# A change to a kernel

A Trainium2 kernel in raw Bass. Each change is traced through the code before it is run; then its result is given, and at the end why.

## The inputs

From the reference program:

~~~python
D_MODEL = 1024
BATCH = 1
SEQ = 256
DEPTH = 2
A_HEADS = 16
A_KV_HEADS = 4
A_HEAD_DIM = 64
A_REP = A_HEADS // A_KV_HEADS
IDX_HEADS = 8
IDX_DIM = 64
IDX_TOPK_MAX = 256
Q_BLOCK = 128
A_Q = A_HEADS * A_HEAD_DIM
A_KV = A_KV_HEADS * A_HEAD_DIM
A_IN = A_Q + 2 * A_KV + IDX_HEADS * IDX_DIM + IDX_DIM + IDX_HEADS
A_SPLITS = (A_Q, A_Q + A_KV, A_Q + 2 * A_KV, A_Q + 2 * A_KV + IDX_HEADS * IDX_DIM,
            A_Q + 2 * A_KV + IDX_HEADS * IDX_DIM + IDX_DIM)
B_HEADS = 4
B_DK = D_MODEL // 2 // B_HEADS
B_DV = D_MODEL // B_HEADS
B_GATE_RANK = 16
B_GATE_TAU = 16.0
B_CHUNK = 64
B_QK = B_HEADS * B_DK
B_V = B_HEADS * B_DV
B_IN = 2 * B_QK + 2 * B_V + B_GATE_RANK
B_SPLITS = (B_QK, 2 * B_QK, 2 * B_QK + B_V, 2 * B_QK + 2 * B_V)
D_FF = 4 * D_MODEL
ROPE_THETA = 500000.0
ROT_DIM = A_HEAD_DIM // 4
LN_EPS = 1e-5
RMS_EPS = 1e-6
DN_ALPHA = (2 * DEPTH) ** 0.25
DN_BETA = (8 * DEPTH) ** -0.25
N_A_LAYERS = (DEPTH + 1) // 2
N_B_LAYERS = DEPTH // 2
DEPTH_2 = 1
def setup_inputs(seed=0):
    out = dict(first_inputs(seed))
    for name, value in second_inputs(seed + 1).items():
        if name != "x":
            out[name + "_2"] = value
    return out
def setup_inputs(seed=0):
    import zlib
    import numpy as np
    out = dict(_drawn_inputs(seed))
    spreads = {}
    factors = {'b_b_a': 4.426,
     'b_g_norm': 8.0,
     'b_fgt_2': 32.856,
     'lam_q1_2': 4.431,
     'lam_k1_2': 3.186,
     'lam_k2_2': 2.822,
     'diff_norm_2': 2.768,
     'b_glu_2': 7.302,
     'conv_dw_b_2': 3.971,
     'conv_ln_g_2': 2.797,
     'conv_ln_b_2': 8.0,
     'b_gate_2': 8.0,
     'ffn_dw_b_2': 3.892}
    for name, (base, spread) in spreads.items():
        noise = np.random.default_rng([zlib.crc32(name.encode()), seed]).standard_normal(out[name].shape)
        drawn = base * np.exp(spread * noise) if base else spread * noise
        out[name] = __import__('jax').numpy.asarray(drawn.astype(out[name].dtype))
    for name, factor in factors.items():
        out[name] = (out[name] * factor).astype(out[name].dtype)
    return out
~~~

## The kernel

This version passes the check below. Parts that the changes do not touch are left out, as marked.

~~~python
import numpy as np
import concourse.bass as bass
from concourse import mybir
from concourse.alu_op_type import AluOpType as ALU
from contextlib import ExitStack
P = 128
S = 256
D = 1024
DB = D // P
RING = 4
UT = 16
UW = UT * P
AHEAD = 3
NEG = -1.0e30
TAKEN = -3.0e38
TOPK = min(256, S // 4)
ALPHA = 4 ** 0.25
# ... lines 18 to 24 stand in the diff
           ("conv_dw_b_2", 4), ("conv_ln_g_2", 4), ("conv_ln_b_2", 4), ("b_gate_2", 32), ("ffn_dw_b_2", 44),
           ("conv_dw_2", 4 * CONV_K), ("sc_w_2", 12), ("ffn_dw_2", 3 * 44)]
COL = {}
# ... lines 28 to 45 stand in the diff
    job, last, n = {}, {}, [0]
    def add(name, i=0, unit=None, banks=1):
        job[name, i] = n[0]
        n[0] += banks
        if unit:
            last[U0[unit] + i] = n[0] - 1
    def units(name, count, banks=1):
        for i in range(count):
            add(name, i, name, banks)
# ... lines 55 to 66 left out
    for layer in range(2):
        for half in range(2):
            units(f"up{layer}{half}", 8); units(f"dn{layer}{half}", 8)
        norm(f"ln{2 * layer + 1}", True)
        if layer == 0:
# ... lines 72 to 82 left out
            add("gla_sq", 0); add("gla_sq", 1)
            units("go", 4); norm("ln2", True)
# ... lines 85 to 91 stand in the diff
    units("br0", 2, 2); units("gate1", 4); units("br1", 2, 2)
# ... lines 93 to 100 stand in the diff
CONSTS = [("ident", P), ("ones", S), ("causal", S), ("chunk", S), ("perm", P), ("level", 7 * 64), ("scan", S),
          ("inv", 1), ("rot", 1), ("norot", 1), ("ln_eps", 1), ("rms_eps", 1), ("one", 1), ("zero", 1)]
CC = {}
for _name, _n in CONSTS:
# ... lines 105 to 124 left out
        half = 32 >> l
# ... lines 126 to 138 left out
def build(nc, units_d, x_d, mem_d, pos_d, vec_d, const_d, narrow_a_d, narrow_b_d, narrow_f_d, w_a2_d, b_fgt_d, lam_d, out_d):
# ... lines 140 to 143 left out
    with ctx:
        def sem(name):
            return ctx.enter_context(nc.semaphore(name))
        def sbuf(name, shape, dt=f32, where=ctx):
            return where.enter_context(nc.sbuf_tensor(name, shape, dt))
        raw = [sbuf(f"raw{i}", [P, UW]) for i in range(RING)]
        whi = [sbuf(f"whi{i}", [P, UW], f32r) for i in range(RING)]
        wlo = [sbuf(f"wlo{i}", [P, UW], f32r) for i in range(RING)]
# ... lines 152 to 160 left out
        def const(name, a=0, b=None):
            n = dict(CONSTS)[name]
            return consts[:, CC[name] + a:CC[name] + (n if b is None else b)]
# ... lines 164 to 170 stand in the diff
        rsum = sbuf("rsum", [P, 2, 2])
        rinv = sbuf("rinv", [P, 2])
# ... lines 173 to 182 left out
        fh, fl, relu0, relu1, sqr0, sqr1 = stage(
            ("fh", [P, 16, S], f32r), ("fl", [P, 16, S], f32r), ("relu0", [P, 2, S]), ("relu1", [P, 2, S]),
            ("sqr0", [P, 2, S]), ("sqr1", [P, 2, S]))
# ... lines 186 to 197 left out
        akT = gate[:, 0:4, :]
        av_tok = gate[:, 4:8, :].rearrange("p (t a) s -> p t (a s)", t=2)
        mtmp = [mtmp0, mtmp1]
# ... lines 201 to 207 stand in the diff
        att = [ctx.enter_context(nc.psum_tensor(f"att{i}", [P, 512], f32)) for i in range(4)]
        raw_full = [sem(f"raw_full{i}") for i in range(RING)]
        hi_ready = sem("hi_ready")
        lo_ready = sem("lo_ready")
        job_done = sem("job_done")
        evac = [sem(f"evac{i}") for i in range(RING)]
# ... lines 214 to 220 left out
        lg_ready, neg_ready, exp_done, p_ready = sem("lg_ready"), sem("neg_ready"), sem("exp_done"), sem("p_ready")
        pT_psum, pT_sb, pv_psum, o_done = sem("pT_psum"), sem("pT_sb"), sem("pv_psum"), sem("o_done")
        centered, squared, sq_used, normed = sem("centered"), sem("squared"), sem("sq_used"), sem("normed")
        relu_done, sqr_done, fhi, flo = sem("relu_done"), sem("sqr_done"), sem("fhi"), sem("flo")
# ... lines 225 to 231 left out
        ff_conv, ff_tanh, ff_y, ff_hi, ff_lo = sem("ff_conv"), sem("ff_tanh"), sem("ff_y"), sem("ff_hi"), sem("ff_lo")
# ... lines 233 to 247 left out
        def per(n, g, step):
            return n if g is None else n + g * step
        def evacuated(eng, j, g=None):
            eng.wait_ge(evac[j % RING], per(j // RING + 1, g, 1))
        def filled(eng, j, g=None):
            eng.wait_ge(job_done, per(j + 1, g, RING))
        class Chain:
            def __init__(self, eng, s):
                self.eng, self.sem, self.n, self.g, self.step = eng, s, 0, None, 0
            def link(self, ins):
                ins.then_inc(self.sem, 1)
                self.n += 1
                self.eng.wait_ge(self.sem, per(self.n, self.g, self.step))
            def enter(self, g, step):
                self.g, self.step, self.first = g, step, self.n
# ... lines 263 to 323 stand in the diff
            def bank(j, g=None):
                if j >= RING:
                    evacuated(pe, j - RING, g)
                return lin[j % RING]
            def three(out, w, a, first, last):
                mm(out, w[0], a[0], start=first, stop=False)
                mm(out, w[0], a[1], start=False, stop=False)
                return mm(out, w[1], a[0], start=False, stop=last)
            def tile(u, i, n=1):
                return (whi[u % RING][:, i * P:(i + n) * P], wlo[u % RING][:, i * P:(i + n) * P])
            def arrived(u, g=None):
                pe.wait_ge(lo_ready, per(u + 1, g, RING))
            def unit_up(u, j, g=None):
                arrived(u, g)
                o = bank(j, g)
                for m in range(2):
# ... lines 340 to 350 stand in the diff
                o = bank(j)
                for t in range(2):
                    for k in range(DB):
                        at = slice(t * P, (t + 1) * P)
                        last = three(o[:, t, :], (xh[:, k, at], xl[:, k, at]), tile(u, 2 * k, 2), k == 0, k == DB - 1)
                last.then_inc(job_done, 1)
            def unit_wide(u, j, a):
                arrived(u)
                for b in range(2):
                    o = bank(j + b)
                    for m in range(2):
                        for k in range(4):
# ... lines 363 to 370 stand in the diff
            def mean_sum(name, j, src, blocks, ready):
                o = bank(j)
# ... lines 373 to 375 left out
                last.then_inc(job_done, 1)
            def square_sum(name, j, blocks=DB):
                o = bank(j)
                for c in range(blocks // 2):
                    pe.wait_ge(squared, squares_before(name) + c + 1)
                    for i in range(2):
# ... lines 382 to 430 stand in the diff
                    att_logits(u0 + s)
                if 2 <= s < n + 2:
                    att_transpose(u0 + s - 2)
                if 3 <= s < n + 3:
                    att_values(u0 + s - 3)
# ... lines 436 to 438 left out
            ups("iq")
# ... lines 440 to 442 left out
            last.then_inc(job_done, 1)
# ... lines 444 to 478 left out
            ups("ao")
# ... lines 480 to 483 left out
            def mlp(layer):
                have(f"mlp{layer}")
                for half in range(2):
                    up, dn = f"up{layer}{half}", f"dn{layer}{half}"
# ... lines 488 to 497 stand in the diff
            pe.wait_ge(gla_loaded, 32)
            ups("gq")
            ups("gk")
# ... lines 501 to 503 left out
            last.then_inc(job_done, 1)
            evacuated(pe, JOB["alow", 0])
            for i in range(2):
# ... lines 507 to 510 left out
                last.then_inc(job_done, 1)
# ... lines 512 to 570 left out
            ups("go")
# ... lines 572 to 629 left out
            ups("xk")
# ... lines 631 to 634 left out
            ups("xq")
# ... lines 636 to 655 stand in the diff
            f = nc.scalar.activation
# ... lines 657 to 659 left out
                return t[:, 2 * c:2 * c + 2, :]
# ... lines 661 to 676 stand in the diff
                j = JOB[name, i]
                f(dst, lin[j % RING][:], ACT.Copy, scale=scale).then_inc(evac[j % RING], 1)
            def split(event, src, ready, n=4):
                for c in range(n):
                    ready(c)
                    f(two(xh, c), two(src, c), ACT.Copy).then_inc(split_hi, 1)
            def squares(name, src, ready, n=4):
                for c in range(n):
                    ready(c)
                    if c >= 2:
                        act.wait_ge(sq_used, used_before(name) + c - 1)
                    f(pr[c % 2][:], two(src, c), ACT.Square).then_inc(squared, 1)
            def deviation(j, width, eps):
                filled(act, j)
                f(std[:], lin[j % RING][:, 0, :], ACT.Sqrt, scale=1.0 / width, bias=eps).then_inc(evac[j % RING], 1)
            def is_normed(name):
                return lambda c: act.wait_ge(normed, NORMED[name] + c + 1)
            def layer_norm(name, event):
                squares(name, z, lambda c: act.wait_ge(centered, CENTERED[name] + c + 1))
# ... lines 696 to 698 left out
            def att_exp(u):
# ... lines 700 to 719 stand in the diff
                if 2 <= s < n + 2:
                    att_transposed(u0 + s - 2)
                if 3 <= s < n + 3:
                    att_result(u0 + s - 3)
# ... lines 724 to 727 left out
            split("x", h, lambda c: act.wait_ge(x_loaded, 16))
# ... lines 729 to 918 left out
            squares("mem", memT, lambda c: act.wait_ge(mem_loaded, 16))
# ... lines 920 to 929 left out
            copy("xv", 1, xv_tok[:, :, S:2 * S])
# ... lines 931 to 939 stand in the diff
                filled(act, j)
                f(two(z, c), lin[j % RING][:], ACT.Copy).then_inc(evac[j % RING], 1)
            squares("post_x", z, lambda c: evacuated(act, JOB["xo", 0] + c))
            deviation(JOB["post_x_sq", 0], D, eps_rms)
# ... lines 944 to 972 stand in the diff
            v = nc.vector
# ... lines 974 to 979 left out
            def psum(j, g=None):
                filled(dve, j, g)
                return lin[j % RING]
            def read_out(ins, j):
                ins.then_inc(evac[j % RING], 1)
            def low(event, src, c):
                dve.wait_ge(split_hi, SPLIT[event] + c + 1)
                v.tensor_tensor(two(xl, c), two(src, c), two(xh, c).bitcast(f32), ALU.subtract).then_inc(split_lo, 1)
# ... lines 988 to 1022 left out
                    v.tensor_tensor(two(h, c), two(h, c), two(z, c), ALU.add).then_inc(normed, 1)
            def residual(name, n, g=None, i=0, blocks=2):
# ... lines 1025 to 1061 stand in the diff
                    att_neg(u0 + s)
                if 1 <= s < n + 1:
                    att_scale(u0 + s - 1)
# ... lines 1065 to 1120 left out
                link(v.tensor_tensor(selbias[:, t, 0:w], selbias[:, t, 0:w], const("causal", P * (1 - t), S), ALU.add))
# ... lines 1122 to 1358 left out
            for c in range(2):
                link(v.tensor_tensor(two(conv, c), two(conv, c), over(rstd), ALU.mult))
                for b in (2 * c, 2 * c + 1):
                    ins = v.tensor_scalar(conv[:, b, :], conv[:, b, :], vcol("conv_ln_g_2", b), vcol("conv_ln_b_2", b), ALU.mult, ALU.add)
                ins.then_inc(conv_normed, 1)
# ... lines 1364 to 1370 left out
            for c in range(4):
                low("out", z, c)
# ... lines 1373 to 1418 stand in the diff
    for pair in blocks:
        cols = np.concatenate([np.arange(c, c + P) for c in pair])
        kb = w.shape[0] // P
        out.append(w[:, cols].reshape(kb, P, len(pair), P).transpose(1, 2, 0, 3).reshape(P, -1))
    return out
# ... lines 1424 to 1429 left out
def tiles_down(w):
    return tiles_up(w, [(i * P,) for i in range(8)])
def weight_units(i):
    a, b, w2, br = i["a_w_in"][0], i["b_w_in"][0], i["w_in_2"][0], i["w_branch_2"][0]
    wg, up, dn = i["w_gate_2"][0], i["w_up_2"][0], i["w_down_2"][0]
    g = {"iq": tiles_up(a, pairs(1536, 4)), "k": tiles_up(a, pairs(1024, 2)), "v": tiles_tok(a, 1280, 1),
         "q": tiles_up(a, pairs(0, 8)), "ao": tiles_up(i["a_w_o"][0], pairs(0, 8)),
         "gq": tiles_up(b, pairs(0, 4)), "gk": tiles_up(b, pairs(512, 4)), "gv": tiles_tok(b, 1024, 4),
         "gr": tiles_up(b, pairs(2048, 8)), "go": tiles_up(i["b_w_o"][0], pairs(0, 8)),
         "aq": tiles_up(w2, pairs(0, 4)), "ak": tiles_up(w2, pairs(512, 4)), "av": tiles_tok(w2, 1024, 2),
         "fq": tiles_up(w2, pairs(1536, 4)), "fk": tiles_up(w2, pairs(2048, 4)), "fv": tiles_tok(w2, 2560, 2)}
# ... lines 1441 to 1444 left out
    for layer in range(2):
        for half in range(2):
# ... lines 1447 to 1452 left out
    g["xq"] = tiles_up(i["w_xq_2"][0], pairs(0, 4))
# ... lines 1454 to 1469 stand in the diff
    import concourse.bacc as bacc
# ... lines 1471 to 1495 left out
~~~

## The check

Each version is built for the chip and then run in the instruction-level simulator with its race detector on. The run must end, and the outputs must be finite and agree with the reference within bounds. A version can fail by a data race, a semaphore race, a deadlock, NaN or inf, wrong values, a read of memory that it has not written, or a refusal by the build. The simulator fills memory that was never written with NaN and refuses most reads of bytes that still belong to an earlier tile. The race detector takes semaphore waits and drains, with what follows from them, as order. Queue order serves between TensorE's matmuls and transposes, except in the row-tile case below; on another engine it does not order a compute instruction's write after an earlier compute instruction's read, whatever the distance. It also counts as data races, when nothing orders them, two engines on one PSUM bank and 32-partition quadrant, reads included; two matmuls from different row tiles of one tiling mode into one bank and quadrant; and two Pool instructions in which different Q7 cores both read or both write the same 16 partitions, the cores being counted from each operand's start partition. A wait on an engine's compute instruction covers its earlier compute instructions. Most reads of SBUF or PSUM bytes last written under another tensor's name are refused, padding included.

## Change 1, to the kernel above

~~~diff
--- before.py
+++ after.py
@@ -18,7 +18,6 @@
 CONV_K = 31
 CPAD = CONV_K - 1
 FB = 22
-FH = FB // 2
 VECTORS = [("ln_mix_g", 16), ("ln_mix_b", 16), ("ln_mlp_g", 16), ("ln_mlp_b", 16), ("b_b_a", 4), ("b_g_norm", 2),
            ("norm_mix_pre_2", 8), ("norm_mix_post_2", 8), ("norm_x_pre_2", 8), ("norm_x_post_2", 8),
            ("norm_mem_2", 8), ("norm_ffn_pre_2", 8), ("norm_ffn_post_2", 8), ("diff_norm_2", 1), ("b_glu_2", 8),
@@ -28,18 +27,19 @@
 for _name, _n in VECTORS:
     COL[_name] = sum(n for m, n in VECTORS[:len(COL)])
 NV = sum(n for _, n in VECTORS)
-UNITS = [("iq", 2, 16), ("k", 1, 16), ("v", 1, 16), ("q", 4, 16), ("ao", 4, 16),
-         ("up00", 8, 16), ("dn00", 8, 16), ("up01", 8, 16), ("dn01", 8, 16),
-         ("gq", 2, 16), ("gk", 2, 16), ("gv", 4, 16), ("gr", 4, 16), ("go", 4, 16),
-         ("up10", 8, 16), ("dn10", 8, 16), ("up11", 8, 16), ("dn11", 8, 16),
-         ("aq", 2, 16), ("ak", 2, 16), ("av", 2, 16), ("fq", 2, 16), ("fk", 2, 16), ("fv", 2, 16),
-         ("c", 4, 16), ("s", 6, 16), ("gate0", 4, 16), ("br0", 2, 16), ("gate1", 4, 16), ("br1", 2, 16),
-         ("gate3", 4, 16), ("br3", 2, 16), ("gate2", 4, 16), ("br2", 2, 16), ("out", 4, 16),
-         ("xk", 2, 16), ("xv", 2, 16), ("xq", 2, 16), ("xo", 2, 16),
-         ("fu0", FH, 16), ("fd0", 8, FH), ("fu1", FH, 16), ("fd1", 8, FH)]
+UNITS = [("iq", 2), ("k", 1), ("v", 1), ("q", 4), ("ao", 4),
+         ("up00", 8), ("dn00", 8), ("up01", 8), ("dn01", 8),
+         ("gq", 2), ("gk", 2), ("gv", 4), ("gr", 4), ("go", 4),
+         ("up10", 8), ("dn10", 8), ("up11", 8), ("dn11", 8),
+         ("aq", 2), ("ak", 2), ("av", 2), ("fq", 2), ("fk", 2), ("fv", 2),
+         ("c", 4), ("s", 6), ("gate0", 4), ("br0", 2), ("gate1", 4), ("br1", 2),
+         ("gate3", 4), ("br3", 2), ("gate2", 4), ("br2", 2), ("out", 4),
+         ("xk", 2), ("xv", 2), ("xq", 2), ("xo", 2),
+         ("fu", FB), ("fd", DB * FB // UT)]
+COUNT = dict(UNITS)
 U0 = {}
 NU = 0
-for _name, _n, _t in UNITS:
+for _name, _n in UNITS:
     U0[_name] = NU
     NU += _n
 def plan():
@@ -85,7 +85,7 @@
     add("pre_mix_sq")
     add("fg")
     for name in ("aq", "ak", "av", "fq", "fk", "fv", "c", "s"):
-        units(name, dict((a, b) for a, b, _ in UNITS)[name])
+        units(name, COUNT[name])
     add("gate0", 0, "gate0"); add("ya_sq", 0); add("ya_sq", 1)
     for i in range(1, 4):
         add("gate0", i, "gate0")
@@ -93,8 +93,11 @@
     units("gate3", 4); units("br3", 2, 2); add("conv_mean"); add("conv_sq"); units("gate2", 4); units("br2", 2, 2)
     units("out", 4); add("mem_sq"); add("post_mix_sq"); units("xk", 2); add("xv", 0, "xv"); add("pre_x_sq")
     add("xv", 1, "xv"); units("xq", 2); units("xo", 2, 2); add("post_x_sq"); add("pre_ffn_sq")
-    for half in range(2):
-        units(f"fu{half}", FH); units(f"fd{half}", 8)
+    units("fu", FB)
+    for i in range(DB):
+        add("fd", i)
+    for u in range(COUNT["fd"]):
+        last[U0["fd"] + u] = job["fd", (UT * u + UT - 1) // FB]
     add("post_ffn_sq")
     return job, last
 JOB, LAST = plan()
@@ -164,7 +167,7 @@
         def vcol(name, i=0):
             return vec[:, COL[name] + i:COL[name] + i + 1]
         ident, ones = const("ident"), const("ones", 0, P)
-        lg = sbuf("lg", [P, 2, S])
+        lg = [sbuf(f"lg{i}", [P, 2, S]) for i in range(2)]
         pr = [sbuf(f"pr{i}", [P, 2, S]) for i in range(2)]
         pT = [sbuf(f"pT{i}", [P, 4, P]) for i in range(2)]
         nmax = sbuf("nmax", [P, 2, 2])
@@ -201,7 +204,7 @@
         memT, xkT, xv_tok, xqT = stage(
             ("memT", [P, DB, S]), ("xkT", [P, 4, S]), ("xv_tok", [P, 2, 512]), ("xqT", [P, 4, S]))
         gh, gl, fpad0, fpad1, fconv, fth, fy = stage(
-            ("gh", [P, FH, S], f32r), ("gl", [P, FH, S], f32r), ("fpad0", [P, 2, 2 + S]), ("fpad1", [P, 2, 2 + S]),
+            ("gh", [P, FB, S], f32r), ("gl", [P, FB, S], f32r), ("fpad0", [P, 2, 2 + S]), ("fpad1", [P, 2, 2 + S]),
             ("fconv", [P, 2, 2, S]), ("fth", [P, 2, S]), ("fy", [P, 2, S]))
         fpad = [fpad0, fpad1]
         lin = [ctx.enter_context(nc.psum_tensor(f"lin{i}", [P, 2, S], f32)) for i in range(RING)]
@@ -263,61 +266,57 @@
             def leave(self, times):
                 assert self.n - self.first == self.step, (self.n - self.first, self.step)
                 self.n, self.g = self.first + times * self.step, None
-        UNITS_ATT = [("A", j, t) for j in range(8) for t in range(2)] + [("D", j, t) for j in range(4) for t in range(2)] \
-            + [("F", j, t) for j in range(4) for t in range(2)] + [("X", j, t) for j in range(4) for t in range(2)]
+        UNITS_ATT = [("A", i, None) for i in range(16)] + [("D", j, t) for j in range(4) for t in range(2)] \
+            + [("F", i, None) for i in range(8)] + [("X", j, None) for j in range(4)]
         ATT0 = {k: [u[0] for u in UNITS_ATT].index(k) for k in "ADFX"}
-        def att_keys(u):
-            k, j, t = UNITS_ATT[u]
-            return S if k == "X" else P * (t + 1)
-        def att_mats(u):
-            return 1 if UNITS_ATT[u][0] == "X" else 2
+        def att_keys(u, m):
+            k, i, t = UNITS_ATT[u]
+            return {"X": S, "D": P * ((t or 0) + 1)}.get(k, P * (m + 1))
+        def att_blocks(u):
+            return [(m, b) for m in range(1 if UNITS_ATT[u][0] == "D" else 2) for b in range(att_keys(u, m) // P)]
+        def att_rows(u):
+            k, i, t = UNITS_ATT[u]
+            return slice(64 * (i % 2), 64 * (i % 2) + 64) if k in "AF" else slice(0, P)
+        def att_cols(u):
+            k, i, t = UNITS_ATT[u]
+            return slice(P * t, P * t + P) if k == "D" else slice(0, S)
         def att_out(u):
-            k, j, t = UNITS_ATT[u]
-            return {"A": qT, "D": aqT, "F": fqT, "X": xqT}[k][:, j, t * P:(t + 1) * P]
+            k, i, t = UNITS_ATT[u]
+            return {"A": qT, "D": aqT, "F": fqT, "X": xqT}[k][att_rows(u), i // 2 if k in "AF" else i, att_cols(u)]
+        def att_scores(u, m):
+            bank, at = (m, 0) if UNITS_ATT[u][0] == "D" else (u % 2, S * m)
+            return att[bank][:, at:at + att_keys(u, m)]
+        def free_after(u, kinds):
+            return u - 1 if u and UNITS_ATT[u][0] in kinds and UNITS_ATT[u - 1][0] in kinds else u
         block = ctx.enter_context(nc.Block())
-        SEGMENTS = []
-        for name, n, tiles in UNITS:
-            if SEGMENTS and SEGMENTS[-1][2] == tiles:
-                SEGMENTS[-1][1] += n
-            else:
-                SEGMENTS.append([U0[name], n, tiles])
         @block.sync
         def _(sp):
-            def load(u, tiles, g=None):
+            def load(u, g=None):
                 if u >= RING:
                     sp.wait_ge(lo_ready, per(u - RING + 1, g, RING))
-                w = tiles * P
-                sp.dma_start(raw[u % RING][:, 0:w], units_d[per(u, g, RING), :, 0:w]).then_inc(raw_full[u % RING], 16)
+                sp.dma_start(raw[u % RING][:], units_d[per(u, g, RING)]).then_inc(raw_full[u % RING], 16)
             sp.dma_start(h[:], x_d).then_inc(x_loaded, 16)
             for u in range(RING):
-                load(u, UT)
-            for start, n, tiles in SEGMENTS:
-                if start == 0:
-                    start, n = RING, n - RING
-                if n >= RING:
-                    with sp.Fori(0, n // RING) as g:
-                        for j in range(RING):
-                            load(start + j, tiles, g)
-                for u in range(start + n // RING * RING, start + n):
-                    load(u, tiles)
+                load(u)
+            with sp.Fori(0, NU // RING - 1) as g:
+                for u in range(RING, 2 * RING):
+                    load(u, g)
+            for u in range(NU // RING * RING, NU):
+                load(u)
             for c in range(4):
                 sp.wait_ge(normed, NORMED["post_ffn"] + c + 1)
                 sp.dma_start(out_d[:, 2 * c:2 * c + 2, :], h[:, 2 * c:2 * c + 2, :]).then_inc(out_stored, 16)
             sp.wait_ge(out_stored, 64)
         @block.gpsimd
         def _(pool):
-            def low_part(u, tiles, g=None):
+            def low_part(u, g=None):
                 pool.wait_ge(hi_ready, per(u + 1, g, RING))
-                w = tiles * P
-                nc.gpsimd.tensor_tensor(wlo[u % RING][:, 0:w], raw[u % RING][:, 0:w],
-                                        whi[u % RING][:, 0:w].bitcast(f32), ALU.subtract).then_inc(lo_ready, 1)
-            for start, n, tiles in SEGMENTS:
-                if n >= RING:
-                    with pool.Fori(0, n // RING) as g:
-                        for j in range(RING):
-                            low_part(start + j, tiles, g)
-                for u in range(start + n // RING * RING, start + n):
-                    low_part(u, tiles)
+                nc.gpsimd.tensor_tensor(wlo[u % RING][:], raw[u % RING][:], whi[u % RING][:].bitcast(f32), ALU.subtract).then_inc(lo_ready, 1)
+            with pool.Fori(0, NU // RING) as g:
+                for u in range(RING):
+                    low_part(u, g)
+            for u in range(NU // RING * RING, NU):
+                low_part(u)
         @block.tensor
         def _(pe):
             mm = nc.tensor.matmul
@@ -340,11 +339,13 @@
                     for k in range(DB):
                         last = three(o[:, m, :], tile(u, m * DB + k), (xh[:, k, :], xl[:, k, :]), k == 0, k == DB - 1)
                 last.then_inc(job_done, 1)
-            def unit_down(u, j, a, n, g=None):
+            def unit_down(u, j, first, g=None):
                 arrived(u, g)
                 o = bank(j, g)
-                for k in range(n):
-                    last = three(o[:, 0, :], tile(u, k), (a[0][:, k, :], a[1][:, k, :]), k == 0, k == n - 1)
+                for k in range(UT):
+                    if first is not None and k % 2 == 0:
+                        pe.wait_ge(flo, first + k // 2 + 1)
+                    last = three(o[:, 0, :], tile(u, k), (fh[:, k, :], fl[:, k, :]), k == 0, k == UT - 1)
                 last.then_inc(job_done, 1)
             def unit_tok(u, j):
                 arrived(u)
@@ -363,8 +364,7 @@
                             last = three(o[:, m, :], tile(u, (2 * b + m) * 4 + k), (a[0][:, k, :], a[1][:, k, :]), k == 0, k == 3)
                     last.then_inc(job_done, 1)
             def ups(name, i0=0, i1=None):
-                n = dict((a, b) for a, b, _ in UNITS)[name]
-                for i in range(i0, n if i1 is None else i1):
+                for i in range(i0, COUNT[name] if i1 is None else i1):
                     unit_up(U0[name] + i, JOB[name, i])
             def have(event, n=4):
                 pe.wait_ge(split_lo, SPLIT[event] + n)
@@ -382,49 +382,47 @@
                         last = mm(o[:, 0, :], ones, pr[c % 2][:, i, :], start=c == i == 0, stop=c == blocks // 2 - 1 and i == 1)
                     last.then_inc(job_done if c == blocks // 2 - 1 else sq_used, 1)
             def att_logits(u):
-                k, j, t = UNITS_ATT[u]
-                at, w = slice(t * P, (t + 1) * P), att_keys(u)
-                if u:
-                    pe.wait_ge(neg_ready, u)
-                for m in range(att_mats(u)):
-                    r, o = slice(64 * m, 64 * m + 64), att[m][:, 0:w]
+                k, i, t = UNITS_ATT[u]
+                if free_after(u, "AFX"):
+                    pe.wait_ge(neg_ready, free_after(u, "AFX"))
+                for m in range(2):
+                    o = att_scores(u, m)
+                    w = att_keys(u, m)
+                    q = slice((m if t is None else t) * P, (m if t is None else t) * P + P)
+                    r = att_rows(u)
                     if k == "A":
-                        keys = kT if j // 2 % 2 == m else kswap
-                        last = mm(o, qT[r, j, at], keys[r, j // 4, 0:w], start=True, stop=True)
+                        keys = kT if i // 4 % 2 == i % 2 else kswap
+                        last = mm(o, qT[r, i // 2, q], keys[r, i // 8, 0:w], start=True, stop=True)
                     elif k == "D":
-                        last = mm(o, aqT[r, j, at], akT[r, j, 0:w], start=True, stop=True)
+                        r = slice(64 * m, 64 * m + 64)
+                        last = mm(o, aqT[r, i, q], akT[r, i, 0:w], start=True, stop=True)
                     elif k == "F":
-                        mm(o, fqT[r, j, at], fkT[r, j, 0:w], start=True, stop=False)
-                        last = mm(o, ident[0:8, 2 * j + m:2 * j + m + 1].broadcast_to([8, P]), fc[:, 0:w], start=False, stop=True)
+                        mm(o, fqT[r, i // 2, q], fkT[r, i // 2, 0:w], start=True, stop=False)
+                        last = mm(o, ident[0:8, i:i + 1].broadcast_to([8, P]), fc[:, 0:w], start=False, stop=True)
                     else:
-                        last = mm(o, xqT[:, j, at], xkT[:, j, :], start=True, stop=True)
+                        last = mm(o, xqT[:, i, q], xkT[:, i, :], start=True, stop=True)
                 last.then_inc(lg_ready, 1)
             def att_transpose(u):
                 pe.wait_ge(p_ready, u + 1)
                 if u:
                     pe.wait_ge(pT_sb, u)
-                mats = 1 if UNITS_ATT[u][0] in "DX" else 2
-                kb = att_keys(u) // P
-                for m in range(mats):
-                    for b in range(kb):
-                        i = m * kb + b
-                        last = nc.tensor.transpose(att[2][:, i * P:(i + 1) * P], pr[u % 2][:, m, b * P:(b + 1) * P], ident)
+                for n, (m, b) in enumerate(att_blocks(u)):
+                    last = nc.tensor.transpose(att[2][:, n * P:(n + 1) * P], pr[u % 2][:, m, b * P:(b + 1) * P], ident)
                 last.then_inc(pT_psum, 1)
             def att_values(u):
-                k, j, t = UNITS_ATT[u]
+                k, i, t = UNITS_ATT[u]
                 pe.wait_ge(pT_sb, u + 1)
-                if u:
-                    pe.wait_ge(o_done, u)
-                kb = att_keys(u) // P
-                for m in range(1 if k in "DX" else 2):
-                    for b in range(kb):
-                        if k == "A":
-                            v, o = v_tok[:, b, 64 * (j // 2):64 * (j // 2) + 64], att[3][64 * m:64 * m + 64, 0:P]
-                        elif k == "F":
-                            v, o = fv_tok[:, b, 64 * (2 * j + m):64 * (2 * j + m) + 64], att[3][64 * m:64 * m + 64, 0:P]
-                        else:
-                            v, o = (av_tok if k == "D" else xv_tok)[:, b, j * P:(j + 1) * P], att[3][:, 0:P]
-                        last = mm(o, v, pT[u % 2][:, m * kb + b, :], start=b == 0, stop=b == kb - 1)
+                if free_after(u, "AF"):
+                    pe.wait_ge(o_done, free_after(u, "AF"))
+                for n, (m, b) in enumerate(att_blocks(u)):
+                    o = att[3][att_rows(u), m * P:(m + 1) * P]
+                    if k == "A":
+                        v = v_tok[:, b, 64 * (i // 4):64 * (i // 4) + 64]
+                    elif k == "F":
+                        v = fv_tok[:, b, 64 * i:64 * i + 64]
+                    else:
+                        v = (av_tok if k == "D" else xv_tok)[:, b, i * P:(i + 1) * P]
+                    last = mm(o, v, pT[u % 2][:, n, :], start=b == 0, stop=b == att_keys(u, m) // P - 1)
                 last.then_inc(pv_psum, 1)
             def att_step(s, u0, n):
                 if s < n:
@@ -488,10 +486,9 @@
                     with pe.Fori(0, 2) as g:
                         for i in range(RING):
                             unit_up(U0[up] + i, JOB[up, i], g)
-                    pe.wait_ge(flo, 8 * (2 * layer + half + 1))
                     with pe.Fori(0, 2) as g:
                         for i in range(RING):
-                            unit_down(U0[dn] + i, JOB[dn, i], (fh, fl), 16, g)
+                            unit_down(U0[dn] + i, JOB[dn, i], None if i else 8 * (2 * layer + half), g)
                 ln_sums(f"ln{2 * layer + 1}", lambda m: JOB[f"dn{layer}1", m])
             mlp(0)
             have("gla")
@@ -636,20 +633,26 @@
             for i in range(2):
                 for name in ("xk", "xv", "xq"):
                     evacuated(pe, JOB[name, i])
-            for s in range(8 + 3):
-                att_step(s, ATT0["X"], 8)
+            for s in range(4 + 3):
+                att_step(s, ATT0["X"], 4)
             have("xo", 2)
             for i in range(2):
                 unit_wide(U0["xo"] + i, JOB["xo", i], (xh, xl))
             square_sum("post_x", JOB["post_x_sq", 0])
             square_sum("pre_ffn", JOB["pre_ffn_sq", 0])
             have("ffn")
-            for half in range(2):
-                ups(f"fu{half}")
-                pe.wait_ge(ff_lo, FH * (half + 1))
-                with pe.Fori(0, 2) as g:
-                    for i in range(RING):
-                        unit_down(U0[f"fd{half}"] + i, JOB[f"fd{half}", i], (gh, gl), FH, g)
+            ups("fu")
+            for n in range(DB * FB):
+                i, k = divmod(n, FB)
+                if n % UT == 0:
+                    arrived(U0["fd"] + n // UT)
+                if k == 0:
+                    o = bank(JOB["fd", i])
+                if i == 0:
+                    pe.wait_ge(ff_lo, k + 1)
+                last = three(o[:, 0, :], tile(U0["fd"] + n // UT, n % UT), (gh[:, k, :], gl[:, k, :]), k == 0, k == FB - 1)
+                if k == FB - 1:
+                    last.then_inc(job_done, 1)
             square_sum("post_ffn", JOB["post_ffn_sq", 0])
         @block.scalar
         def _(act):
@@ -661,16 +664,15 @@
             def high_part(u, g=None, used=None):
                 if u >= NU:
                     return
-                tiles = [t for s, n, t in SEGMENTS if s <= u < s + n][0]
                 act.wait_ge(raw_full[u % RING], per(16 * (u // RING + 1), g, 16))
                 if u >= RING:
                     act.wait_ge(job_done, per(LAST[u - RING] + 1 if used is None else used, g, RING))
-                f(whi[u % RING][:, 0:tiles * P], raw[u % RING][:, 0:tiles * P], ACT.Copy).then_inc(hi_ready, 1)
+                f(whi[u % RING][:], raw[u % RING][:], ACT.Copy).then_inc(hi_ready, 1)
             def unit(name, i):
                 high_part(U0[name] + i + AHEAD)
                 filled(act, JOB[name, i])
             def passed(name):
-                for i in range(dict((a, b) for a, b, _ in UNITS)[name]):
+                for i in range(COUNT[name]):
                     high_part(U0[name] + i + AHEAD)
             def copy(name, i, dst, scale=1.0):
                 unit(name, i)
@@ -700,20 +702,21 @@
                 act.wait_ge(neg_ready, u + 1)
                 if u >= 2:
                     act.wait_ge(pT_psum, u - 1)
-                w = att_keys(u)
-                for m in range(att_mats(u)):
-                    last = f(pr[u % 2][:, m, 0:w], lg[:, m, 0:w], ACT.Exp, scale=-1.0, bias=nmax[:, u % 2, m:m + 1],
+                for m in range(2):
+                    w = att_keys(u, m)
+                    last = f(pr[u % 2][:, m, 0:w], lg[u % 2][:, m, 0:w], ACT.Exp, scale=-1.0, bias=nmax[:, u % 2, m:m + 1],
                              accum_out=rsum[:, u % 2, m:m + 1])
                 last.then_inc(exp_done, 1)
             def att_transposed(u):
                 act.wait_ge(pT_psum, u + 1)
                 if u >= 2:
                     act.wait_ge(pv_psum, u - 1)
-                n = (1 if UNITS_ATT[u][0] in "DX" else 2) * att_keys(u) // P
+                n = len(att_blocks(u))
                 f(pT[u % 2][:, 0:n, :], att[2][:, 0:n * P].rearrange("p (n q) -> p n q", q=P), ACT.Copy).then_inc(pT_sb, 1)
             def att_result(u):
                 act.wait_ge(pv_psum, u + 1)
-                f(att_out(u), att[3][:, 0:P], ACT.Copy).then_inc(o_done, 1)
+                n = 1 if UNITS_ATT[u][0] == "D" else 2
+                f(att_out(u), att[3][att_rows(u), 0:n * P], ACT.Copy).then_inc(o_done, 1)
             def att_step(s, u0, n):
                 if s < n:
                     att_exp(u0 + s)
@@ -931,9 +934,9 @@
             split("xq", z, is_normed("pre_x"))
             for i in range(2):
                 copy("xq", i, two(xqT, i))
-            for s in range(8 + 3):
-                att_step(s, ATT0["X"], 8)
-            split("xo", xqT, lambda c: act.wait_ge(o_done, ATT0["X"] + 4 * c + 4), 2)
+            for s in range(4 + 3):
+                att_step(s, ATT0["X"], 4)
+            split("xo", xqT, lambda c: act.wait_ge(o_done, ATT0["X"] + 2 * c + 2), 2)
             passed("xo")
             for c in range(4):
                 j = JOB["xo", 0] + c
@@ -944,29 +947,27 @@
             squares("pre_ffn", h, is_normed("post_x"))
             deviation(JOB["pre_ffn_sq", 0], D, eps_rms)
             split("ffn", z, is_normed("pre_ffn"))
-            for half in range(2):
-                u0 = FH * half
-                for s in range(FH + 2):
-                    if s < FH:
-                        u = u0 + s
-                        unit(f"fu{half}", s)
-                        if u >= 2:
-                            act.wait_ge(ff_conv, u - 1)
-                        j = JOB[f"fu{half}", s]
-                        f(fpad[u % 2][:, :, 2:], lin[j % RING][:], ACT.Copy).then_inc(evac[j % RING], 1)
-                    if 1 <= s < FH + 1:
-                        u = u0 + s - 1
-                        act.wait_ge(ff_conv, u + 1)
-                        if u >= 2:
-                            act.wait_ge(ff_y, u - 1)
-                        f(fth[:, u % 2, :], fconv[:, u % 2, 0, :], ACT.Tanh, scale=0.5).then_inc(ff_tanh, 1)
-                    if s >= 2:
-                        u = u0 + s - 2
-                        act.wait_ge(ff_y, u + 1)
-                        f(gh[:, s - 2, :], fy[:, u % 2, :], ACT.Copy).then_inc(ff_hi, 1)
-                for i in range(8):
-                    high_part(U0[f"fd{half}"] + i + AHEAD)
-            squares("post_ffn", z, lambda c: evacuated(act, JOB["fd1", 2 * c + 1]))
+            for s in range(FB + 2):
+                if s < FB:
+                    u = s
+                    unit("fu", u)
+                    if u >= 2:
+                        act.wait_ge(ff_conv, u - 1)
+                    j = JOB["fu", u]
+                    f(fpad[u % 2][:, :, 2:], lin[j % RING][:], ACT.Copy).then_inc(evac[j % RING], 1)
+                if 1 <= s < FB + 1:
+                    u = s - 1
+                    act.wait_ge(ff_conv, u + 1)
+                    if u >= 2:
+                        act.wait_ge(ff_y, u - 1)
+                    f(fth[:, u % 2, :], fconv[:, u % 2, 0, :], ACT.Tanh, scale=0.5).then_inc(ff_tanh, 1)
+                if s >= 2:
+                    u = s - 2
+                    act.wait_ge(ff_y, u + 1)
+                    f(gh[:, u, :], fy[:, u % 2, :], ACT.Copy).then_inc(ff_hi, 1)
+            for i in range(COUNT["fd"]):
+                high_part(U0["fd"] + i + AHEAD)
+            squares("post_ffn", z, lambda c: evacuated(act, JOB["fd", 2 * c + 1]))
             deviation(JOB["post_ffn_sq", 0], D, eps_rms)
         @block.vector
         def _(dve):
@@ -1025,37 +1026,34 @@
                 j = JOB[name, i]
                 read_out(v.scalar_tensor_tensor(out=two(z, i), in0=two(h, i), scalar=ALPHA, in1=psum(j)[:], op0=ALU.mult, op1=ALU.add), j)
             def att_neg(u):
-                k, j, t = UNITS_ATT[u]
-                w = att_keys(u)
+                k, i, t = UNITS_ATT[u]
                 dve.wait_ge(lg_ready, u + 1)
-                if u:
-                    dve.wait_ge(exp_done, u)
-                for m in range(att_mats(u)):
+                if u >= 2:
+                    dve.wait_ge(exp_done, u - 1)
+                for m in range(2):
+                    w = att_keys(u, m)
                     if k == "A":
-                        mask = selbias[:, t, 0:w]
+                        mask = selbias[:, m, 0:w]
                     elif k == "X":
                         mask = const("zero").broadcast_to([P, S])
                     else:
-                        mask = const("chunk" if k == "D" else "causal", P * (1 - t), S)
-                    last = v.tensor_tensor_reduce(out=lg[:, m, 0:w], in0=att[m][:, 0:w], in1=mask, scale=-(128 if k == "X" else 64) ** -0.5,
+                        mask = const("chunk" if k == "D" else "causal", P * (1 - (m if t is None else t)), S)
+                    last = v.tensor_tensor_reduce(out=lg[u % 2][:, m, 0:w], in0=att_scores(u, m), in1=mask, scale=-(128 if k == "X" else 64) ** -0.5,
                                                   scalar=3.0e38, op0=ALU.add, op1=ALU.min, accum_out=nmax[:, u % 2, m:m + 1])
                 last.then_inc(neg_ready, 1)
             def att_scale(u):
-                k, j, t = UNITS_ATT[u]
-                n, w = att_mats(u), att_keys(u)
                 dve.wait_ge(exp_done, u + 1)
                 if u:
                     dve.wait_ge(p_ready, u)
-                link(v.reciprocal(rinv[:, 0:n], rsum[:, u % 2, 0:n]))
-                p0, p1 = pr[u % 2][:, 0, 0:w], pr[u % 2][:, 1, 0:w]
-                if k == "D":
+                link(v.reciprocal(rinv[:], rsum[:, u % 2, :]))
+                p0, p1 = [pr[u % 2][:, m, 0:att_keys(u, m)] for m in range(2)]
+                if UNITS_ATT[u][0] == "D":
                     link(v.tensor_tensor(rinv[:, 1:2], rinv[:, 1:2], lamt[:, 4:5], ALU.mult))
                     link(v.tensor_scalar(p1, p1, rinv[:, 1:2], None, ALU.mult))
                     last = v.scalar_tensor_tensor(out=p0, in0=p0, scalar=rinv[:, 0:1], in1=p1, op0=ALU.mult, op1=ALU.subtract)
                 else:
-                    last = v.tensor_scalar(p0, p0, rinv[:, 0:1], None, ALU.mult)
-                    if n == 2:
-                        last = v.tensor_scalar(p1, p1, rinv[:, 1:2], None, ALU.mult)
+                    v.tensor_scalar(p0, p0, rinv[:, 0:1], None, ALU.mult)
+                    last = v.tensor_scalar(p1, p1, rinv[:, 1:2], None, ALU.mult)
                 last.then_inc(p_ready, 1)
             def att_step(s, u0, n):
                 if s < n:
@@ -1373,46 +1371,40 @@
             rms("mem", memT, memT, "norm_mem_2", "mem")
             rms_residual("post_mix", "norm_mix_post_2")
             rms("pre_x", h, z, "norm_x_pre_2", "xq")
-            for s in range(8 + 1):
-                att_step(s, ATT0["X"], 8)
+            for s in range(4 + 1):
+                att_step(s, ATT0["X"], 4)
             for c in range(2):
                 low("xo", xqT, c)
             rms_residual("post_x", "norm_x_post_2")
             for i in range(2):
                 link(v.memset(fpad[i][:, :, 0:2], 0.0))
             rms("pre_ffn", h, z, "norm_ffn_pre_2", "ffn")
-            for half in range(2):
-                u0 = FH * half
-                for s in range(FH + 2):
-                    if s < FH:
-                        u = u0 + s
-                        evacuated(dve, JOB[f"fu{half}", s])
-                        for m in range(2):
-                            x, acc, b = fpad[u % 2][:, m, :], fconv[:, u % 2, m, :], FB * m + u
-                            link(v.tensor_scalar(acc, x[:, 0:S], vcol("ffn_dw_2", b), vcol("ffn_dw_b_2", b), ALU.mult, ALU.add))
-                            link(v.scalar_tensor_tensor(out=acc, in0=x[:, 1:1 + S], scalar=vcol("ffn_dw_2", 2 * FB + b), in1=acc, op0=ALU.mult, op1=ALU.add))
-                            ins = v.scalar_tensor_tensor(out=acc, in0=x[:, 2:2 + S], scalar=vcol("ffn_dw_2", 4 * FB + b), in1=acc, op0=ALU.mult, op1=ALU.add)
-                            if m == 0:
-                                link(ins)
-                        ins.then_inc(ff_conv, 1)
-                    if 1 <= s < FH + 1:
-                        u = u0 + s - 1
-                        dve.wait_ge(ff_tanh, u + 1)
-                        if u >= 2:
-                            dve.wait_ge(ff_lo, u - 1)
-                        link(v.scalar_tensor_tensor(out=fy[:, u % 2, :], in0=fth[:, u % 2, :], scalar=1.0, in1=fconv[:, u % 2, 0, :], op0=ALU.add, op1=ALU.mult))
-                        v.scalar_tensor_tensor(out=fy[:, u % 2, :], in0=fy[:, u % 2, :], scalar=0.5, in1=fconv[:, u % 2, 1, :], op0=ALU.mult, op1=ALU.mult).then_inc(ff_y, 1)
-                    if s >= 2:
-                        u = u0 + s - 2
-                        dve.wait_ge(ff_hi, u + 1)
-                        v.tensor_tensor(gl[:, s - 2, :], fy[:, u % 2, :], gh[:, s - 2, :].bitcast(f32), ALU.subtract).then_inc(ff_lo, 1)
-                for i in range(8):
-                    j = JOB[f"fd{half}", i]
-                    p = psum(j)
-                    if half == 0:
-                        read_out(v.tensor_copy(z[:, i, :], p[:, 0, :]), j)
-                    else:
-                        read_out(v.tensor_tensor(z[:, i, :], z[:, i, :], p[:, 0, :], ALU.add), j)
+            for s in range(FB + 2):
+                if s < FB:
+                    u = s
+                    evacuated(dve, JOB["fu", u])
+                    for m in range(2):
+                        x, acc, b = fpad[u % 2][:, m, :], fconv[:, u % 2, m, :], FB * m + u
+                        link(v.tensor_scalar(acc, x[:, 0:S], vcol("ffn_dw_2", b), vcol("ffn_dw_b_2", b), ALU.mult, ALU.add))
+                        link(v.scalar_tensor_tensor(out=acc, in0=x[:, 1:1 + S], scalar=vcol("ffn_dw_2", 2 * FB + b), in1=acc, op0=ALU.mult, op1=ALU.add))
+                        ins = v.scalar_tensor_tensor(out=acc, in0=x[:, 2:2 + S], scalar=vcol("ffn_dw_2", 4 * FB + b), in1=acc, op0=ALU.mult, op1=ALU.add)
+                        if m == 0:
+                            link(ins)
+                    ins.then_inc(ff_conv, 1)
+                if 1 <= s < FB + 1:
+                    u = s - 1
+                    dve.wait_ge(ff_tanh, u + 1)
+                    if u >= 2:
+                        dve.wait_ge(ff_lo, u - 1)
+                    link(v.scalar_tensor_tensor(out=fy[:, u % 2, :], in0=fth[:, u % 2, :], scalar=1.0, in1=fconv[:, u % 2, 0, :], op0=ALU.add, op1=ALU.mult))
+                    v.scalar_tensor_tensor(out=fy[:, u % 2, :], in0=fy[:, u % 2, :], scalar=0.5, in1=fconv[:, u % 2, 1, :], op0=ALU.mult, op1=ALU.mult).then_inc(ff_y, 1)
+                if s >= 2:
+                    u = s - 2
+                    dve.wait_ge(ff_hi, u + 1)
+                    v.tensor_tensor(gl[:, u, :], fy[:, u % 2, :], gh[:, u, :].bitcast(f32), ALU.subtract).then_inc(ff_lo, 1)
+            for i in range(DB):
+                j = JOB["fd", i]
+                read_out(v.tensor_copy(z[:, i, :], psum(j)[:, 0, :]), j)
             rms_residual("post_ffn", "norm_ffn_post_2")
 def tiles_up(w, blocks):
     out = []
@@ -1454,16 +1446,9 @@
     g["xk"] = tiles_up(i["w_xkv_2"][0], pairs(0, 4))
     g["xv"] = tiles_tok(i["w_xkv_2"][0], 512, 2)
     g["xo"] = tiles_wide(i["w_xo_2"][0])
-    for half in range(2):
-        g[f"fu{half}"] = tiles_up(up, [(P * b, P * (FB + b)) for b in range(FH * half, FH * half + FH)])
-        g[f"fd{half}"] = tiles_down(dn[FH * P * half:FH * P * (half + 1)])
-    out = np.zeros((NU, P, UW), np.float32)
-    for name, n, tiles in UNITS:
-        assert len(g[name]) == n, name
-        for k, unit in enumerate(g[name]):
-            assert unit.shape[1] == tiles * P, name
-            out[U0[name] + k, :, 0:tiles * P] = unit
-    return out
+    g["fu"] = tiles_up(up, [(P * b, P * (FB + b)) for b in range(FB)])
+    g["fd"] = np.split(np.concatenate(tiles_down(dn), 1), COUNT["fd"], 1)
+    return np.stack([unit for name, _ in UNITS for unit in g[name]])
 def by_partition(w):
     return np.ascontiguousarray(w.reshape(-1, P, w.shape[1]).transpose(1, 0, 2))
 def kernel(**inputs):
~~~

### Trace

1. Hunks in order.
 - Constants: `FH` goes; `UNITS` become pairs plus `COUNT`; `fu` is 22 units and `fd` is `DB * FB // UT` = 11.
 - `plan`: `fu` 22 jobs, `fd` 8 jobs without unit, `last` set for the fd units.
 - SBUF: `lg` becomes two buffers; `gh`, `gl` grow to 22 blocks.
 - Attention tables: A and F units are one head with both query tiles; X is one head; D is unchanged. Logits use bank `u % 2` for A, F, X.
 - `sp`, `pool`: one loop over all units.
 - PE: `unit_down` waits on `flo` piecemeal; attention rewritten; the fd loop crosses units.
 - ACT, DVE: matching attention and FFN loops. Host: weight packing.

2. Unit numbers. Through `xo` the counts sum to 12+32+16+32+12+10+24+4+8 = 150. `fu` is 150..171, `fd` 172..182, NU = 183. Loads: 0..3, then `sp.Fori(0, NU // RING - 1)` is 44 trips of u = 4..7, reaching 4*43+7 = 179, then 180..182. In the first trip, u=4 waits `lo_ready` >= 1; in the last, u=179 waits 176. Pool has 45 trips to 179, then 180..182. No unit is skipped or repeated, and `raw` is refilled only after Pool has read it.

3. Host packing. `tiles_up` for `fu` gives 2*8*128 = 2048 columns. `tiles_down(dn)` gives eight arrays of 22*128 = 2816; concatenated 22528, split by 11 is 2048 each. Tile n = 22i + k, which PE reads as unit `n // UT`, tile `n % UT`. The layouts agree.

4. Does the fd release match its last reader? `(UT * u + UT - 1) // FB`: u=0 gives job 0, u=1 gives 31//22 = 1, u=10 gives 175//22 = 7. ACT's final `unit("fu", 21)` converts unit 174; the loop after converts 175..182. Unit 176 waits for fd job 0, which needs tiles 0..21, units 172 and 173, both converted already. Job 2 (tiles 44..65) needs 176, so it asks only for job 0 to be done. Unit 182 waits `LAST[178]`, tile 111, job 5; job 7 (tiles 154..175) needs 181 and 182, and 181 waits on job 4 (tile 95). There is no cycle. `arrived` is called at n = 16 inside job 0, so the crossing is covered.

5. FFN data. Job 0 waits `ff_lo` >= k+1 before block k; DVE increments after writing `gl[:, u, :]`, which followed `ff_hi`, so both parts are ready. Later jobs read settled blocks. `gh` is never rewritten, so dropping the half boundary loses no needed wait. `z` is written by `tensor_copy` after `psum(j)`; the old z readers finished before `have("ffn")`. `squares` waits for fd job 2c+1, and this wait, on DVE's increment, covers 2c. The 22 steps of `fpad`, `fth`, `fy` keep the u-1 waits of two slots.

6. `unit_down`: for i=0, `flo` reaches `first` + k//2 + 1; at k=14 this is first+8, the value formerly waited for. Trip g=1 repeats satisfied waits. The per-increment meaning (two blocks) rests on left-out DVE lines; eight increments for 16 blocks fits it.

7. Logits banks. `free_after` gives 0 for u=0 and 1, then u-1: u=2 waits `neg_ready` >= 1, unit 0, the former user of bank 0; u=15 waits 14. At u=16 (D) it waits 16, at 24 (first F) 24, at 32 (X after F) 31, whose covered unit 30 held bank 0. So DVE never reads the bank PE writes. Extents: m=1 starts at column 256 and is 256 wide, ending at 512, within one bank.

8. Do row tiles meet in one bank? A: i%2 = u%2, so bank 0 takes rows 0..63 and bank 1 rows 64..127. F starts at 24, even, so the same. D places row tile m in bank m. In odd F units a K=64 matmul at row 64 and the K=8 `ident[0:8]` matmul share bank 1. Those are different tiling modes, 64 and 32 rows, while the rule concerns one mode. The start of m=1 clears the bank's bits, but m=0's group has ended in issue order, and the Trainium skill's PSUM page says that only bits are cleared, not data.

9. Values. A unit u writes `att[3]` rows 64*(u%2), and waits `o_done` >= u-1, so unit u-2 with the same quadrants has been copied. ACT may read unit u-1 meanwhile in the other two quadrants; the PSUM page states that different quadrants of one bank may be accessed together. D and X wait for all earlier units; first F waits 24. The groups for m=0 and m=1 run one after the other, cols 0..127 and 128..255.

10. Heads. Old j, m map to i = 2j+m: keys `i // 8`, swap test `i // 4 % 2 == i % 2`, values 64*(i//4), fc row i. These equal the old expressions. Masks: tile m uses `selbias[:, m]` and `P * (1 - m)`, widths 128 and 256, equal to `att_keys`. Block counts are A 3, D 1 or 2, X 4, within `pT`'s four.

11. Softmax slots. `att_neg(u)` waits `exp_done` >= u-1, freeing `lg[u % 2]` and the `nmax` slot from u-2. `att_exp` waits `pT_psum` >= u-1, freeing `pr` and also `rsum`, since that transpose followed `p_ready`. Both `rsum` columns are written for every kind, so `reciprocal(rinv[:], ...)` reads nothing unset. The unlinked p0 scaling touches bytes disjoint from p1's, and the increment on p1 covers it.

12. Output in place. `att_result` overwrites only its own head's rows, after its logits. For X, `o_done` at ATT0+2c+2 covers heads 2c and 2c+1. For A, four units still cover two blocks, so an unchanged 4c+4 style wait would still hold; those lines are left out.

13. Space. `gh`+`gl` add 22528 B and `lg` 2048 B. That FFN stage is 45056+4128+4096+2048+2048 = 57376 B. The weight rings are 98304 B. Some of the other stages and small tensors are left out, so no total can be formed; a refusal cannot be shown, though the growth is the main uncertainty.

14. Weighing: no fault follows from the printed lines. The riskiest new access is PE writing half of `att[3]` while ACT reads the other half; `pe.wait_ge(o_done, free_after(u, "AF"))` with `att_rows` closes it. The forecast is a pass, with SBUF space as the residual doubt.

Verdict before the run: it passes the check (chance of passing: 82 in 100).

### Result

The version passed the check.

## Why change 1 passed

A near version failed with a data race:

~~~text
PsumBankConflict: PSUM bank conflict (core 0): PE WRITE(att0) and the earlier PE WRITE(att0) both use PSUM bank 4, partitions 0-31, and nothing orders them: the earlier instruction is PE instruction #433 and engine PE is only synchronized with PE instructions through #432. PSUM collision: two Tensor Engine matmuls from different row tiles (stationary operands at SBUF partitions 0 and 64, tiling mode 64x128) write the same PSUM bank quadrant (partitions 0-127 and 0-127) without ordering. The PE array runs different row tiles of one tiling mode concurrently; on trn2 this is NRT error 1004 (PSUM_COLLISION) at 4 or more fp32 columns per matmul and silently wrong sums at 1-2 columns.
[cut]
~~~

From that version to this one (the hunks that bear on the fault; 6 others are left out):

~~~diff
--- before.py
+++ after.py
@@ -267,15 +267,26 @@
                 assert self.n - self.first == self.step, (self.n - self.first, self.step)
                 self.n, self.g = self.first + times * self.step, None
-        UNITS_ATT = [("A", j, t) for j in range(8) for t in range(2)] + [("D", j, t) for j in range(4) for t in range(2)] \
-            + [("F", j, t) for j in range(4) for t in range(2)] + [("X", j, t) for j in range(4) for t in range(2)]
+        UNITS_ATT = [("A", i, None) for i in range(16)] + [("D", j, t) for j in range(4) for t in range(2)] \
+            + [("F", i, None) for i in range(8)] + [("X", j, None) for j in range(4)]
         ATT0 = {k: [u[0] for u in UNITS_ATT].index(k) for k in "ADFX"}
-        def att_keys(u):
-            k, j, t = UNITS_ATT[u]
-            return S if k == "X" else P * (t + 1)
-        def att_mats(u):
-            return 1 if UNITS_ATT[u][0] == "X" else 2
+        def att_keys(u, m):
+            k, i, t = UNITS_ATT[u]
+            return {"X": S, "D": P * ((t or 0) + 1)}.get(k, P * (m + 1))
+        def att_blocks(u):
+            return [(m, b) for m in range(1 if UNITS_ATT[u][0] == "D" else 2) for b in range(att_keys(u, m) // P)]
+        def att_rows(u):
+            k, i, t = UNITS_ATT[u]
+            return slice(64 * (i % 2), 64 * (i % 2) + 64) if k in "AF" else slice(0, P)
+        def att_cols(u):
+            k, i, t = UNITS_ATT[u]
+            return slice(P * t, P * t + P) if k == "D" else slice(0, S)
         def att_out(u):
-            k, j, t = UNITS_ATT[u]
-            return {"A": qT, "D": aqT, "F": fqT, "X": xqT}[k][:, j, t * P:(t + 1) * P]
+            k, i, t = UNITS_ATT[u]
+            return {"A": qT, "D": aqT, "F": fqT, "X": xqT}[k][att_rows(u), i // 2 if k in "AF" else i, att_cols(u)]
+        def att_scores(u, m):
+            bank, at = (m, 0) if UNITS_ATT[u][0] == "D" else (u % 2, S * m)
+            return att[bank][:, at:at + att_keys(u, m)]
+        def free_after(u, kinds):
+            return u - 1 if u and UNITS_ATT[u][0] in kinds and UNITS_ATT[u - 1][0] in kinds else u
         block = ctx.enter_context(nc.Block())
         @block.sync
@@ -372,20 +383,23 @@
                     last.then_inc(job_done if c == blocks // 2 - 1 else sq_used, 1)
             def att_logits(u):
-                k, j, t = UNITS_ATT[u]
-                at, w = slice(t * P, (t + 1) * P), att_keys(u)
-                if u >= 2:
-                    pe.wait_ge(neg_ready, u - 1)
-                for m in range(att_mats(u)):
-                    r, o = slice(64 * m, 64 * m + 64), att[u % 2][:, S * m:S * m + w]
+                k, i, t = UNITS_ATT[u]
+                if free_after(u, "AFX"):
+                    pe.wait_ge(neg_ready, free_after(u, "AFX"))
+                for m in range(2):
+                    o = att_scores(u, m)
+                    w = att_keys(u, m)
+                    q = slice((m if t is None else t) * P, (m if t is None else t) * P + P)
+                    r = att_rows(u)
                     if k == "A":
-                        keys = kT if j // 2 % 2 == m else kswap
-                        last = mm(o, qT[r, j, at], keys[r, j // 4, 0:w], start=True, stop=True)
+                        keys = kT if i // 4 % 2 == i % 2 else kswap
+                        last = mm(o, qT[r, i // 2, q], keys[r, i // 8, 0:w], start=True, stop=True)
                     elif k == "D":
-                        last = mm(o, aqT[r, j, at], akT[r, j, 0:w], start=True, stop=True)
+                        r = slice(64 * m, 64 * m + 64)
+                        last = mm(o, aqT[r, i, q], akT[r, i, 0:w], start=True, stop=True)
                     elif k == "F":
-                        mm(o, fqT[r, j, at], fkT[r, j, 0:w], start=True, stop=False)
-                        last = mm(o, ident[0:8, 2 * j + m:2 * j + m + 1].broadcast_to([8, P]), fc[:, 0:w], start=False, stop=True)
+                        mm(o, fqT[r, i // 2, q], fkT[r, i // 2, 0:w], start=True, stop=False)
+                        last = mm(o, ident[0:8, i:i + 1].broadcast_to([8, P]), fc[:, 0:w], start=False, stop=True)
                     else:
-                        last = mm(o, xqT[:, j, at], xkT[:, j, :], start=True, stop=True)
+                        last = mm(o, xqT[:, i, q], xkT[:, i, :], start=True, stop=True)
                 last.then_inc(lg_ready, 1)
             def att_transpose(u):
@@ -393,27 +407,21 @@
                 if u:
                     pe.wait_ge(pT_sb, u)
-                mats = 1 if UNITS_ATT[u][0] in "DX" else 2
-                kb = att_keys(u) // P
-                for m in range(mats):
-                    for b in range(kb):
-                        i = m * kb + b
-                        last = nc.tensor.transpose(att[2][:, i * P:(i + 1) * P], pr[u % 2][:, m, b * P:(b + 1) * P], ident)
+                for n, (m, b) in enumerate(att_blocks(u)):
+                    last = nc.tensor.transpose(att[2][:, n * P:(n + 1) * P], pr[u % 2][:, m, b * P:(b + 1) * P], ident)
                 last.then_inc(pT_psum, 1)
             def att_values(u):
-                k, j, t = UNITS_ATT[u]
+                k, i, t = UNITS_ATT[u]
                 pe.wait_ge(pT_sb, u + 1)
-                if u >= 2:
-                    pe.wait_ge(o_done, u - 1)
-                at = slice(P * (u % 2), P * (u % 2) + P)
-                kb = att_keys(u) // P
-                for m in range(1 if k in "DX" else 2):
-                    for b in range(kb):
-                        if k == "A":
-                            v, o = v_tok[:, b, 64 * (j // 2):64 * (j // 2) + 64], att[3][64 * m:64 * m + 64, at]
-                        elif k == "F":
-                            v, o = fv_tok[:, b, 64 * (2 * j + m):64 * (2 * j + m) + 64], att[3][64 * m:64 * m + 64, at]
-                        else:
-                            v, o = (av_tok if k == "D" else xv_tok)[:, b, j * P:(j + 1) * P], att[3][:, at]
-                        last = mm(o, v, pT[u % 2][:, m * kb + b, :], start=b == 0, stop=b == kb - 1)
+                if free_after(u, "AF"):
+                    pe.wait_ge(o_done, free_after(u, "AF"))
+                for n, (m, b) in enumerate(att_blocks(u)):
+                    o = att[3][att_rows(u), m * P:(m + 1) * P]
+                    if k == "A":
+                        v = v_tok[:, b, 64 * (i // 4):64 * (i // 4) + 64]
+                    elif k == "F":
+                        v = fv_tok[:, b, 64 * i:64 * i + 64]
+                    else:
+                        v = (av_tok if k == "D" else xv_tok)[:, b, i * P:(i + 1) * P]
+                    last = mm(o, v, pT[u % 2][:, n, :], start=b == 0, stop=b == att_keys(u, m) // P - 1)
                 last.then_inc(pv_psum, 1)
             def att_step(s, u0, n):
~~~

The easiest place to break was the logits bank. For A, F and X, two query tiles of one head now share one `att` bank, so no two unordered matmuls put there may come from different row tiles of one tiling mode.

For A, F and X, `att_scores` gives bank `u % 2`, and `att_rows` gives A and F rows `64 * (i % 2)`. A starts at unit 0 and F at unit 24, both even, so bank 0 gets rows 0..63 and bank 1 rows 64..127. X uses all 128 rows. D still uses both row halves, but in banks 0 and 1 through `(m, 0)`, as `att[m]` did before the change.

The near version took `r` as `slice(64 * m, 64 * m + 64)` and wrote `att[u % 2][:, S * m:S * m + w]`. Rows 0 and 64 then met in one bank in back-to-back matmuls. That matches the message: stationary operands at partitions 0 and 64, mode 64x128, both writing `att0`, PE instruction #433 unordered. The pair is likely the first A unit's m = 0 and m = 1.

The deciding rule is in the message and the PSUM skill page: row tiles of one tiling mode must not share a bank and quadrant unordered, and queue order does not help. Disjoint columns do not matter.

Odd F units still mix a K = 64 matmul at row 64 with the K = 8 one at row 0. The checker accepts it; the chip was not run.

The trace in hindsight. The forecast was right. Step 8 decided it, asking whether row tiles meet in one bank and finding `att_rows` and D's bank m. The recounts agree: 183 units, 44 load trips, fd releases, 22528 B of `gh`/`gl` growth.

Step 14 named `att[3]` as the riskiest access, while the failure shown was in the logits. Step 9's closing is sound too: the near version's `att[3]` writes shared quadrants with ACT's read of the preceding unit, likely a further conflict, though the message shown does not report it. The passing version lacks it, by opposite halves in A and F and full `o_done` waits in D and X.

Steps 6, 12 and 13 rested partly on left-out lines. The pass settles step 13's space doubt.

To carry over. When attention scores are regrouped so that several matmuls share a PSUM bank and quadrant, check each one's stationary start partition: matmuls from row tiles 0 and 64 of one tiling mode need separate banks or quadrants, or a wait or an explicit drain between them, even in different columns.
